# A change to a kernel

A Trainium2 kernel in Tile. Each change is traced through the code before it is run; then its result is given, and at the end why.

## The inputs

From the reference program:

~~~python
D_MODEL = 1024
BATCH = 1
SEQ = 512
DEPTH = 1
HEAD_DIM = 64
N_HEADS_FOX = 8
N_HEADS_MOBA = 8
FOX_WIDTH = N_HEADS_FOX * HEAD_DIM
MOBA_WIDTH = N_HEADS_MOBA * HEAD_DIM
MIX_WIDTH = FOX_WIDTH + MOBA_WIDTH
IN_WIDTH = 3 * FOX_WIDTH + 3 * MOBA_WIDTH + N_HEADS_FOX
Q_BLOCK = 128
MOBA_BLOCK = 256
MOBA_TOPK = 3
MOBA_Q_CHUNK = 64
NUM_BUCKETS = 32
MAX_DISTANCE = 128
N_EXPERTS = 32
TOP_K = 4
D_EXPERT = D_MODEL
SWIGLU_LIMIT = 7.0
SWIGLU_ALPHA = 1.702
EXPERT_ROW_BLOCK = 128
RMS_EPS = 1e-6
kernel_name = "hybrid_fox_moba_moe_block"
_drawn_inputs = setup_inputs
def setup_inputs(seed: int = 0) -> dict:
    key = jax.random.key(seed)
    ks = jax.random.split(key, 20)
    nrm = jax.random.normal
    f32 = jnp.float32
    return {
        "x": nrm(ks[0], (BATCH, SEQ, D_MODEL), f32),
        "c": nrm(ks[1], (BATCH, D_MODEL), f32),
        "w_ada": nrm(ks[2], (DEPTH, D_MODEL, 6 * D_MODEL), f32) * (0.5 * D_MODEL ** -0.5),
        "b_ada": nrm(ks[3], (DEPTH, 6 * D_MODEL), f32) * 0.01,
        "g_pre_mix": 1.0 + 0.05 * nrm(ks[4], (DEPTH, D_MODEL), f32),
        "g_post_mix": 1.0 + 0.05 * nrm(ks[5], (DEPTH, D_MODEL), f32),
        "w_in": nrm(ks[6], (DEPTH, D_MODEL, IN_WIDTH), f32) * D_MODEL ** -0.5,
        "b_forget": nrm(ks[7], (DEPTH, N_HEADS_FOX), f32) * 0.1,
        "rel_bias": nrm(ks[8], (NUM_BUCKETS, N_HEADS_MOBA), f32) * 0.5,
        "w_out": nrm(ks[9], (DEPTH, MIX_WIDTH, D_MODEL), f32) * MIX_WIDTH ** -0.5,
        "g_pre_ffn": 1.0 + 0.05 * nrm(ks[10], (DEPTH, D_MODEL), f32),
        "g_post_ffn": 1.0 + 0.05 * nrm(ks[11], (DEPTH, D_MODEL), f32),
        "w_router": nrm(ks[12], (DEPTH, D_MODEL, N_EXPERTS), f32) * D_MODEL ** -0.5,
        "b_router": nrm(ks[13], (DEPTH, N_EXPERTS), f32) * 0.01,
        "w_gate_up": nrm(ks[14], (DEPTH, N_EXPERTS, D_MODEL, 2 * D_EXPERT), f32) * D_MODEL ** -0.5,
        "b_gate_up": nrm(ks[15], (DEPTH, N_EXPERTS, 2 * D_EXPERT), f32) * 0.01,
        "w_down": nrm(ks[16], (DEPTH, N_EXPERTS, D_EXPERT, D_MODEL), f32) * D_EXPERT ** -0.5,
        "b_down": nrm(ks[17], (DEPTH, N_EXPERTS, D_MODEL), f32) * 0.01,
    }
def setup_inputs(seed=0):
    import zlib
    import numpy as np
    out = dict(_drawn_inputs(seed))
    spreads = {}
    factors = {'g_post_ffn': 3.962, 'b_router': 2.857, 'b_gate_up': 8.0, 'b_down': 8.0}
    for name, (base, spread) in spreads.items():
        noise = np.random.default_rng([zlib.crc32(name.encode()), seed]).standard_normal(out[name].shape)
        drawn = base * np.exp(spread * noise) if base else spread * noise
        out[name] = jnp.asarray(drawn.astype(out[name].dtype))
    for name, factor in factors.items():
        out[name] = (out[name] * factor).astype(out[name].dtype)
    return out
~~~

## The kernel

This version passes the check below. Parts that the changes do not touch are left out, as marked.

~~~python
import math
from contextlib import ExitStack
import numpy as np
import concourse.bacc as bacc
import concourse.bass as bass
import concourse.tile as tile
from concourse import mybir
from concourse.bass_utils import run_bass_kernel_spmd
F32 = mybir.dt.float32
F32R = mybir.dt.float32r
BF = mybir.dt.bfloat16
I32 = mybir.dt.int32
AF = mybir.ActivationFunctionType
OP = mybir.AluOpType
PSUM = bass.MemoryType.PSUM
S, D, NE = 512, 1024, 32
# ... lines 17 to 20 left out
RANK = [0] * NE
for _r, _p in enumerate(sorted(range(1, NE), key=lambda p: -CAP[p])):
    RANK[_p] = _r + 1
# ... lines 24 to 31 stand in the diff
    def __init__(self, nc):
        self.nc = nc
        self.pools = []
        self.srcs, self.tiles, self.where = [], {}, {}
# ... lines 36 to 38 left out
    def add(self, src, view):
        self.srcs.append((src, view))
        return len(self.srcs) - 1
# ... lines 42 to 48 left out
    def issue(self, most=1 << 30, eng=None):
        end = min(len(self.srcs), self.limit, self.issued + most)
        while self.issued < end:
# ... lines 52 to 60 left out
            self.tiles[self.issued] = v
            self.where[self.issued] = p
            self.issued += 1
    def take_in(self, i, tile, src):
        self.tiles[i] = tile
        self.nc.sync.dma_start(tile, src)
        self.where[i] = [None, 1, "", 1, True]
    def release(self, i, issue=True):
        self.where.pop(i)[3] -= 1
        del self.tiles[i]
        if issue:
            self.issue()
def kview(k):
    return lambda t: t.rearrange("p (k c) -> p k c", k=k)
def build(tc, io, dbg=None):
    nc = tc.nc
    with ExitStack() as ctx:
# ... lines 78 to 82 left out
        W = Loader(nc)
        W.add_pool(ring, 5, "raw")
        def wk(w, k0, nk, c0, ncol):
            return w[k0 * 128:(k0 + nk) * 128, c0:c0 + ncol].rearrange("(k p) c -> p k c", p=128)
        SH_M, SC_M, GT_M, SH_F, SC_F, GT_F = range(6)
        ada_ids, v_ids, qk_ids, wo_ids = {}, {}, {}, {}
        def add_ada(ch, half, kk):
            ada_ids[ch, half, kk] = W.add(wk(w_ada, 4 * kk, 4, ch * 1024 + half * 512, 512), kview(4))
        def add_v(g, half):
            v_ids[g, half] = W.add(wk(w_in, 4 * half, 4, 1024 + 1536 * g, 512), kview(4))
        def add_qk(q2, j):
            c0 = (0 if q2 < 2 else 1536) + 256 * (q2 % 2) + 512 * j
            qk_ids[q2, j] = W.add(wk(w_in, 0, 8, c0, 256), kview(8))
        def add_wo(k):
            wo_ids[k] = W.add(wk(w_out, 2 * k, 2, 0, 1024), kview(2))
        for q in range(4):
            for ch in (SC_M, SH_M):
                ada_ids[ch, q] = W.add(wk(w_ada, 0, 8, ch * 1024 + q * 256, 256), kview(8))
# ... lines 101 to 113 left out
                add_ada(ch, half, j)
        for k in range(4):
            add_wo(k)
# ... lines 117 to 130 stand in the diff
        def lazy_src(p, o):
            def src():
                if p not in sp_reg:
                    sp_reg[p] = expert_reg(p, mybir.EngineType.SP)
# ... lines 135 to 151 stand in the diff
        wsp = ph1.enter_context(tc.tile_pool(name="wsp", bufs=3))
        big = ph1.enter_context(tc.tile_pool(name="big", bufs=3))
        tri = big.tile([128, 512], F32, name="tri", tag="big", padded_shape=[128, 4096])
# ... lines 155 to 182 left out
        def rstd(ss, r):
# ... lines 184 to 186 left out
            nc.gpsimd.tensor_tensor(r, t, mh[:m].to_broadcast([m, n]), op=OP.pow)
# ... lines 188 to 193 left out
        selxd = tc.dram_tile([XSLOTS, NE], F32, name="selxd")
# ... lines 195 to 207 left out
        def mac_step(n=1):
            for _ in range(n):
                if not macs:
                    return
                ch, half, k = macs.pop(0)
                i = ada_ids[ch, half, k // 4]
                c = cond[:, k:k + 1]
                if k == 0:
                    mac[0] = long1.tile([128, 512], F32, name="acc", tag="acc", bufs=2)
                    nc.vector.tensor_scalar(mac[0], W.tiles[i][:, 0], c, None, op0=OP.mult)
                else:
                    nc.vector.scalar_tensor_tensor(mac[0], W.tiles[i][:, k % 4], c, mac[0], op0=OP.mult, op1=OP.add)
# ... lines 220 to 223 left out
        def ada_cols(psp, tag, bufs):
            while pend:
                ch, half, acc = pend.pop(0)
# ... lines 227 to 231 left out
        def split(raw, hi, lo, lo_eng=None):
            nc.scalar.activation(hi, raw, AF.Copy)
            (lo_eng or nc.gpsimd).tensor_tensor(lo, raw, hi.bitcast(F32), op=OP.subtract)
        wsplit = {}
        def qk_split(p, j):
            raw = W.tiles[qk_ids[p // 2, j]][:, :, 128 * (p % 2):128 * (p % 2) + 128]
            hi = wsp.tile([128, 8, 128], F32R, name="whi", tag="whi")
            lo = wsp.tile([128, 8, 128], F32R, name="wlo", tag="wlo")
            split(raw, hi, lo)
            if p % 2:
                W.release(qk_ids[p // 2, j])
            wsplit[p, j] = hi, lo
        with ExitStack() as st:
# ... lines 245 to 259 left out
            nc.sync.dma_start(bf_b, io["b_forget"].to_broadcast([128, 8]))
# ... lines 261 to 263 left out
            nc.sync.dma_start(br, io["b_router"].to_broadcast([128, 32]))
# ... lines 265 to 271 left out
            nc.scalar.activation(e, colT[:, 80:88], AF.Exp, scale=-1.0)
# ... lines 273 to 279 left out
            xT = big.tile([128, 8, 512], F32, name="xT", tag="big")
            junk = xT[:, 6:8].rearrange("p a b -> p (a b)")
            for t in range(4):
                nc.scalar.activation(junk, x_sb[:, t], AF.Square, accum_out=ss[:, t:t + 1])
                rstd(ss[:, t:t + 1], rs[:, t:t + 1])
                if t:
                    nc.scalar.activation(x_sb[:, t - 1], x_sb[:, t - 1], AF.Copy, scale=rs[:, t - 1:t])
            nc.scalar.activation(x_sb[:, 3], x_sb[:, 3], AF.Copy, scale=rs[:, 3:4])
            def x_transpose(k):
# ... lines 289 to 291 left out
                nc.scalar.activation(xT[:, k], px, AF.Copy)
            NPE = {SC_M: 3, SH_M: 2}
            aq, todo_q = {}, [(q, ch, k) for q in range(4) for ch in (SC_M, SH_M) for k in range(8 - NPE[ch])]
            def ada_macs(n):
                for _ in range(n):
                    q, ch, k = todo_q.pop(0)
                    if k == 0:
                        aq[q, ch] = xp.tile([128, 256], F32, name="accq", tag="accq", bufs=4)
                    a, w, c = aq[q, ch], W.tiles[ada_ids[ch, q]], cond[:, k:k + 1]
# ... lines 301 to 306 left out
            def ada_pool(q, ch):
                if not NPE[ch]:
                    return
                w = W.tiles[ada_ids[ch, q]]
                X = [128, 256]
                ts = xp.tile([128, 2, 256], F32, name="accp", tag="accp", bufs=2)
                for k in range(8 - NPE[ch], 8):
                    t = ts[:, k % 2]
                    nc.gpsimd.tensor_tensor(t, w[:, k], cond[:, k:k + 1].to_broadcast(X), op=OP.mult)
# ... lines 316 to 319 left out
            def ada_sums(q):
                ps = {}
                for ch in (SC_M, SH_M):
                    a = aq.pop((q, ch))
                    p = ps[ch] = ps1.tile([128, 2], F32, name="adaq", tag="adac", bufs=2)
                    parts = [aq.pop((q, ch, 1)), a] if NPE[ch] else [a]
# ... lines 326 to 345 left out
            def v_split(g, k, eng):
# ... lines 347 to 349 left out
                hi, lo = vsp[g, k // 2]
# ... lines 351 to 353 left out
            def v_mm(g, k):
                hi, lo = vsp[g, k // 2]
# ... lines 356 to 475 left out
        with ExitStack() as st:
# ... lines 477 to 481 left out
            def qk_proj(p, j):
                hi, lo = wsplit.pop((p, j))
# ... lines 484 to 612 left out
            def wo_split(k):
                if k < 3:
                    hi = wsp.tile([128, 1024], F32R, name="whi", tag="whi")
                    lo = wsp.tile([128, 1024], F32R, name="wlo", tag="wlo")
                elif k < 7:
                    if k == 3:
                        WO["t"] = long1.tile([128, 4, 2, 1024], F32R, name="hT", tag="hT")
                    hi, lo = WO["t"][:, k - 3, 0], WO["t"][:, k - 3, 1]
                else:
                    w = WO["w"]
                    hi, lo = w[:, 0:1024], w[:, 1024:2048]
# ... lines 624 to 633 left out
            def wo_mm(t, k, cs=(0, 1)):
# ... lines 635 to 637 left out
                hi, lo = WO[k]
# ... lines 639 to 670 left out
            for h in range(16):
# ... lines 672 to 703 left out
                if h == 10:
# ... lines 705 to 709 left out
                    nc.gpsimd.tensor_tensor(sw, wr, rowc[:, 2, :, None].to_broadcast([128, 8, 32]), op=OP.mult)
                    nc.vector.tensor_reduce(cst, sw.rearrange("p k e -> p e k"), axis=mybir.AxisListType.X, op=OP.add)
                if h == 11:
                    rows_out(0, 3, "T", 2)
                    pcs = ps2.tile([128, 32], F32, name="pcs", tag="T", bufs=2)
                    nc.tensor.matmul(pcs, ones.to_broadcast([128, 128]), cst, start=True, stop=True)
                    nc.vector.tensor_tensor(cst, pcs, br, op=OP.add)
                    nc.vector.tensor_tensor(wr, wr, rowc[:, 1, :, None].to_broadcast([128, 8, 32]), op=OP.mult)
# ... lines 718 to 730 left out
                if h == 3:
                    for t in range(5):
                        nc.sync.dma_start(accd[128 * t:128 * t + 128].rearrange("p (a b) -> p a b", b=128),
                                          zeros[:, None, :].to_broadcast([128, 8, 128]))
# ... lines 735 to 739 left out
        post = ctx.enter_context(tc.tile_pool(name="post", bufs=1, side="right", reuse_waits="tile"))
# ... lines 741 to 752 left out
        for b_ in range(1, NE + 1):
            if b_ == NE or CAP[b_] != CAP[a_] or RANK[b_] - b_ != RANK[a_] - a_:
# ... lines 755 to 770 left out
        nc.vector.tensor_copy(RT[:, :, :, 1], scol[:, 2:3, None].to_broadcast([128, 32, 4]))
# ... lines 772 to 779 left out
        oh = post.tile([128, 4, 4, 32], F32, name="oh")
        ag = post.tile([128, 4, 32], F32, name="ag")
# ... lines 782 to 784 left out
        with ExitStack() as st:
            pt_ = st.enter_context(tc.tile_pool(name="pt", bufs=1, side="right", reuse_waits="tile"))
# ... lines 787 to 789 left out
            def row_load(a):
                nc.sync.dma_start(rowb[:, a], rowd[a:a + 1].to_broadcast([128, 1024]))
            H = [slice(0, 512), slice(512, 1024)]
            xh = [long1.tile([128, 512], F32, name="acc", tag="acc", bufs=2) for _ in range(2)]
            rawt = pt_.tile([128, 2048], F32, name="rawt")
            xh = [rawt[:, H[0]], rawt[:, H[1]], pt_.tile([128, 512], F32, name="xh"), *xh]
# ... lines 796 to 808 left out
            def squares_x(t, c):
# ... lines 810 to 812 left out
                nc.vector.tensor_tensor_reduce(out=jb, in0=xt, in1=x, scale=1.0, scalar=0.0, op0=OP.mult, op1=OP.add,
                                               accum_out=ss[:, 2 + c:3 + c])
            def post_norm(t):
# ... lines 816 to 823 left out
                del SS[t], pso[t]
                xt = XP[:, t % 2]
                for c in range(2):
# ... lines 827 to 833 stand in the diff
                nc.vector.tensor_tensor(ss[:, 8:11], v[:, :, 0], v[:, :, 1], op=OP.add)
                nc.vector.tensor_scalar(ss[:, 8:9], ss[:, 8:9], 2.0, None, op0=OP.mult)
# ... lines 836 to 846 left out
            def norm_h(t):
# ... lines 848 to 853 left out
                if t < 2:
                    nc.scalar.activation(h2, xt, AF.Copy, scale=r[:, 1:2])
# ... lines 856 to 861 left out
            def post_T(t):
                xt, r = NR[t]
                hT2 = XP[:, 3].rearrange("p (k c) -> p k c", c=128)
                for c in range(2):
# ... lines 866 to 869 left out
                    nc.scalar.activation(hT2[:, 4 * c:4 * c + 4].rearrange("p a b -> p (a b)"), pt, AF.Copy)
# ... lines 871 to 878 left out
            def route_a(t):
                pl, r = pls.pop(t)
# ... lines 881 to 885 left out
                nc.vector.tensor_tensor(oh[:, t], iotaf[:, None, :32].to_broadcast([128, 4, 32]),
                                        i8[:, :4, None].to_broadcast([128, 4, 32]), op=OP.is_equal)
                with nc.allow_low_precision(reason="sums of 0s and one 1"):
                    nc.vector.tensor_reduce(At[:, t], oh[:, t].rearrange("p k e -> p e k"), axis=mybir.AxisListType.X,
# ... lines 890 to 896 left out
            def gate_exp():
                nc.vector.tensor_tensor(ge4, m8[:, :, 0:4], m8[:, :, 0:1].to_broadcast([128, 4, 4]), op=OP.subtract)
                nc.scalar.activation(ge4, ge4, AF.Exp)
            def gates():
                nc.vector.tensor_reduce(m8[:, :, 0], ge4, axis=mybir.AxisListType.X, op=OP.add)
                nc.vector.reciprocal(m8[:, :, 0], m8[:, :, 0])
                nc.vector.tensor_tensor(ge4, ge4, m8[:, :, 0:1].to_broadcast([128, 4, 4]), op=OP.mult)
                nc.vector.tensor_tensor(oh, oh, ge4[:, :, :, None].to_broadcast([128, 4, 4, 32]), op=OP.mult)
                nc.vector.tensor_reduce(ag, oh.rearrange("p t k e -> p t e k"), axis=mybir.AxisListType.X, op=OP.add)
                for j in range(3):
                    R = RT[:, :, :, 3 + j].rearrange("p e t -> p t e")
                    nc.vector.tensor_copy(R, ag)
                    if j < 2:
                        nc.vector.tensor_tensor(ag, ag, R, op=OP.subtract)
# ... lines 911 to 918 left out
            W.limit = moe_ids[1, 0]
# ... lines 920 to 957 left out
            mo1 = ctx.enter_context(tc.tile_pool(name="mo1", bufs=1, reuse_waits="tile"))
            bt = mo1.tile([96, 3072], BF, name="bt")
            nc.scalar.dma_start(bt, btd)
            xg = [mo1.tile([128, 1024], F32, name=f"xg{i}") for i in range(2)]
            nc.gpsimd.memset(xg[0], 0.0)
            def hi_lo(raw, rounded=True):
                hi = mo1.tile([128, 2048], F32R, name="mhi", tag="whi", bufs=4)
                lo = mo1.tile([128, 2048], F32R, name="mlo", tag="wlo", bufs=4)
                if rounded:
                    nc.scalar.activation(hi, raw, AF.Copy)
                return hi, lo
            def lo_part(eng, raw, hi, lo, a, b):
                eng.tensor_tensor(lo[:, a:b], raw[:, a:b], hi[:, a:b].bitcast(F32), op=OP.subtract)
            def first_raw(n):
                return W.tiles[moe_ids[0, n]].rearrange("p k c -> p (k c)")
# ... lines 973 to 975 left out
            W.release(moe_ids[0, 0], False)
# ... lines 977 to 989 left out
        mo = ctx.enter_context(tc.tile_pool(name="mo", bufs=2, reuse_waits="tile"))
        pm = ctx.enter_context(tc.tile_pool(name="pm", bufs=1, space=PSUM, reuse_waits="tile"))
        class Block:
            def __init__(self, weights, sel, tiles, whole=False):
                self.weights, self.sel, self.tiles, self.w = weights, sel, tiles, {}
                self.whole = whole
        class Tokens:
            def __init__(self, pos, R, slots, m=128, second=False, last=False, down="dn", whole=False):
                self.pos, self.R, self.slots, self.ps, self.a = pos, R, slots, {}, {}
                self.n, self.m, self.second = slots.shape[1], m, second
                self.side, self.last, self.down = self.n <= 64, last, "gu" if second else down
                self.whole = whole
        def stage_p(T, cols=slice(0, 6)):
            T.P = mo.tile([128, 4, 128], BF, name="P", tag="P")[:, :, :T.n]
            X = [128, 4, T.n]
            nc.vector.tensor_tensor(T.P, T.slots[:, None, :].to_broadcast(X), T.pos.to_broadcast(X), op=OP.is_equal)
            T.Rc = tokens_cols(T, cols)
        def tokens_cols(T, cols):
            R = mo.tile([128, 4, 6], BF, name="R", tag="R")
# ... lines 1009 to 1011 left out
        def slot_sums(T, R):
            n = R.shape[2]
            pr = pm.tile([128, 6], F32, name="pr", tag="tr", bufs=2)[:T.n, :n]
            for t in range(4):
                nc.tensor.matmul(pr, T.P[:, t], R[:, t], start=(t == 0), stop=(t == 3))
            sr = mo.tile([128, 6], F32, name="sr", tag="sr")[:T.n, :n]
            nc.vector.tensor_copy(sr, pr)
            return sr
        def stage_r(T, x):
            sr = slot_sums(T, T.Rc)
            T.g = mo.tile([128, 2], F32, name="g", tag="g", bufs=6)[:T.n]
            T.idx = mo.tile([128, 1], I32, name="idx", tag="idx", bufs=6)[:T.n]
# ... lines 1024 to 1034 left out
        def to_T(src, hi, lo):
            n, c = src.shape
            pt = pm.tile([128, 512], F32, name="ptr", tag="tr", bufs=2)
            pt = pt.rearrange("p (k n) -> p k n", n=n)[:, :c // 128]
            for k in range(c // 128):
                nc.tensor.transpose(pt[:, k], src[:, 128 * k:128 * k + 128], identf[:n, :n])
            nc.scalar.activation(hi, pt, AF.Copy)
            if lo is not None:
                nc.vector.tensor_tensor(lo, pt, hi.bitcast(F32), op=OP.subtract)
        class Parts:
            def __init__(self, t, n):
                self.side, self.whole = n <= 64, False
# ... lines 1047 to 1050 left out
            def halves(self, ks):
                return self.t[:, 0, ks], self.t[:, 1, ks]
            def mm(self, ps, kt, hi, lo, stop, start=False):
                if self.side:
                    x = self.both[:, kt]
                    p = [(x, hi), (x, lo)]
                else:
                    x, y = self.t[:, 0, kt], self.t[:, 1, kt]
                    p = [(x, hi), (x, lo), (y, hi)]
                for i, (x, w) in enumerate(p):
                    nc.tensor.matmul(ps, x, w, start=start and i == 0, stop=stop and i == len(p) - 1)
        class Whole:
            def __init__(self, t, n):
                self.whole = True
                self.t = t.rearrange("p a b -> p (a b)")[:, :8 * n].rearrange("p (k n) -> p k n", n=n)
            def halves(self, ks):
                return self.t[:, ks], None
            def mm(self, ps, kt, w):
                a = 64 * (kt % 2)
                nc.tensor.matmul(ps[a:a + 64], self.t[:, kt], w, start=kt < 2, stop=kt > 5)
        def parts_T(T, c, bufs):
            if T.whole:
                tag, X = (c + "Tn", [128, 16, 64]) if T.last and c == "a" else (c + "Tm", [128, 16, 128])
                return Whole(mo.tile(X, F32, name=c + "T", tag=tag, bufs=1 if tag == "aTn" else bufs), T.n)
            half = T.second or T.last and c == "a"
            X = [128, 16, 64 if half else 128]
            tag, bufs = (c + "Tn", 1) if half else (c + "Tm", bufs)
            return Parts(mo.tile(X, F32R, name=c + "T", tag=tag, bufs=bufs), T.n)
        def stage_x(T):
            T.xT = parts_T(T, "x", 2)
            m = 4 if T.n > 64 else 8
            for k in range(0, 8, m):
                to_T(T.x[:, 128 * k:128 * (k + m)], *T.xT.halves(slice(k, k + m)))
        def w_split(B, n):
            if B.whole:
                return
            raw, free = B.weights(n)
# ... lines 1088 to 1175 stand in the diff
        def position(p):
            def weights(n):
                i = moe_ids[p, n]
                return W.tiles[i].rearrange("p k c -> p (k c)"), lambda: W.release(i)
            return Block(weights, selb[:, p:p + 1], [], HALF[p])
        def tokens(p):
            e = expert_reg(p, mybir.EngineType.DVE) if p else 0
            es = bass.ds(e, 1) if p else slice(0, 1)
            pos = posT[:, es].rearrange("p a t -> p t a")
            R = RT[:, es].rearrange("p a t c -> p (a t) c")
            return [Tokens(pos, R, slot1[:, i:i + (64 if CAP[p] - i <= 64 else 128)], min(CAP[p] - i, 128), i > 0,
                           p == NE - 1, whole=HALF[p]) for i in range(0, CAP[p], 128)]
        def last_cols():
            T = blocks[NE - 1].tiles[0]
            for a in range(0, 128, 64):
                nc.vector.tensor_copy(last[a:a + T.m], T.g[:T.m, 0:1])
            p = T.pos[:, :, 0]
            nc.vector.tensor_scalar(keep, p, 0.0, None, op0=OP.is_equal)
            nc.vector.scalar_tensor_tensor(keep, p, float(T.m), keep, op0=OP.is_gt, op1=OP.add)
# ... lines 1195 to 1201 stand in the diff
            nc.vector.tensor_tensor(nx[:, 0:1], ncol[:, 0:1], nx[:, 0:1], op=OP.subtract)
            nc.vector.tensor_scalar(nx[:, 1:2], nx[:, 0:1], 0.0, None, op0=OP.is_gt)
            nc.vector.scalar_tensor_tensor(nx[:, 2:3], nx[:, 0:1], 128.0, nx[:, 1:2], op0=OP.is_gt, op1=OP.add)
            nc.vector.scalar_tensor_tensor(nx[:, 3:4], nx[:, 0:1], 256.0, nx[:, 2:3], op0=OP.is_gt, op1=OP.add)
            nc.vector.scalar_tensor_tensor(xb[:, 0:1], nx[:, 0:1], 384.0, nx[:, 3:4], op0=OP.is_gt, op1=OP.add)
            yield
            px = pm.tile([32, 3, 32], F32, name="px2", tag="tr", bufs=2)
# ... lines 1209 to 1215 stand in the diff
            jc = scol[0:32, 2:3]
            nc.vector.scalar_tensor_tensor(w, px[:, 2], 1.0 / 128, xs[:, 0], op0=OP.mult, op1=OP.subtract)
            nc.vector.tensor_scalar(w, w, jc, 128.0, op0=OP.add, op1=OP.mult)
            sel = mo.tile([32, 32], F32, name="selx", bufs=1)
            nc.vector.tensor_scalar(sel, xs[:, 0], jc, None, op0=OP.is_le)
            nc.vector.scalar_tensor_tensor(sel, xs[:, 1], jc, sel, op0=OP.is_gt, op1=OP.mult)
            nc.gpsimd.dma_start(selxd, sel)
            xv = mo.tile([32, 2], F32, name="xv", bufs=1)
            nc.vector.tensor_tensor(w, w, sel, op=OP.mult)
            nc.vector.tensor_reduce(xv[:, 0:1], w, axis=mybir.AxisListType.X, op=OP.add)
            nc.gpsimd.dma_start(m128d, xv[:, 0:1])
            nc.vector.tensor_tensor(w, iotaf[0:32], sel, op=OP.mult)
# ... lines 1228 to 1230 left out
            pe_ = pm.tile([1, 32], F32, name="pe", tag="tr", bufs=2)
# ... lines 1232 to 1234 left out
        blocks = [position(p) for p in range(NE)]
        last = mo.tile([128, 5], F32, name="last", bufs=1)
        last, keep = last[:, 0:1], last[:, 1:5]
        def prepare(p):
            blocks[p].tiles = tokens(p)
            for T in blocks[p].tiles:
                stage_p(T, slice(0, 6 if p else 3))
        def fetch(p):
            for T in blocks[p].tiles:
                x = xg[p % 2]
                if T.second:
                    x = mo.tile([128, 1024], F32, name="x2nd", tag="aTn", bufs=1)
# ... lines 1247 to 1253 stand in the diff
            nc.vector.tensor_scalar(less, key, ncol[:, 1:2], None, op0=OP.is_lt)
            pk = pm.tile([32, 1], F32, name="pk", tag="tr", bufs=2)
            nc.tensor.matmul(pk, less, onesb[:32, 0:1], start=True, stop=True)
            nc.vector.tensor_copy(ncol[:, 1:2], pk)
            nc.vector.tensor_scalar(onehot, rankr, ncol[:, 1:2], None, op0=OP.is_equal)
        def order():
            pk = pm.tile([96, 32], F32, name="pk", tag="tr", bufs=2)
            nc.tensor.matmul(pk, ecol.to_broadcast([32, 96]), onehot, start=True, stop=True)
# ... lines 1262 to 1265 left out
        def after(p, n, f, *a):
            later.setdefault((p, n), []).append((f, a))
        def each(f, p, *a):
            for T in blocks[p].tiles:
                f(T, *a)
        def parts(p, n, f, *a):
            at = seq.index((p, n))
            for k in range(3):
                def run(k=k):
                    for T in blocks[p].tiles:
                        for m in [k] if T.side and (p, n) != (NE - 2, 11) else [range(3), (), ()][k]:
                            f(T, *a, m)
                after(*seq[at + k], run)
        after(NE - 2, 8, last_cols)
# ... lines 1280 to 1293 stand in the diff
        split_to = 2
        prepare(0)
        fetch(0)
        W.issue(eng=nc.gpsimd)
        nc.vector.tensor_scalar(selb[:, 0:1], scol[0:96, 3:4], 0.0, None, op0=OP.is_equal)
        pc_ = pm.tile([32, 32], F32, name="pcnt", tag="tr", bufs=2)
# ... lines 1300 to 1302 left out
        pn = pm.tile([32, 1], F32, name="pn", tag="tr", bufs=2)
# ... lines 1304 to 1308 left out
        for n in (1, 2):
            lo_part(nc.vector, first_raw(n), *first[n], 0, LO_V)
            lo_part(nc.gpsimd, first_raw(n), *first[n], LO_V, 2048)
            W.release(moe_ids[0, n])
        nc.gpsimd.memset(xg[1], 0.0)
# ... lines 1314 to 1320 stand in the diff
            if i == 0:
                order()
# ... lines 1323 to 1339 stand in the diff
            if i in (16, 18, 22):
                next(further)
        gt = W.take(W.slot())[:, 0:1024]
        nc.sync.dma_start(gt, rowd[3:4].to_broadcast([128, 1024]))
        nreg = nc.values_load(nxt, min_val=0, max_val=XSLOTS - 1)
        with tc.For_i(0, nreg, 1) as xj:
            xe = nc.values_load(eid[0:1, bass.ds(xj, 1)], engines=(mybir.EngineType.SP,), min_val=0, max_val=NE - 1)
            row = selxd[bass.ds(xj, 1)]
            sb = mo.tile([128, 33], F32, name="sb", bufs=1)
            nc.sync.dma_start(sb[:, 0:32], row.to_broadcast([128, 32]))
            nc.sync.dma_start(sb[:, 32:33], m128d[bass.ds(xj, 1)].to_broadcast([128, 1]))
            sc = mo.tile([96, 1], F32, name="sc", bufs=1)
            for i in range(3):
                nc.sync.dma_start(sc[32 * i:32 * i + 32], row.rearrange("a b -> b a"))
            scr = mo.tile([96, 1], BF, name="scr", bufs=1)
            nc.vector.tensor_copy(scr, sc)
            sb4 = sb[:, 0:32, None].to_broadcast([128, 32, 4])
            px = mo.tile([128, 1, 4], F32, name="px", bufs=1)
            Rx = mo.tile([128, 4, 6], BF, name="Rx", bufs=1)
# ... lines 1359 to 1365 stand in the diff
                    nc.vector.tensor_copy(Rx[:, :, 2 + i], rx)
                else:
# ... lines 1368 to 1374 stand in the diff
            stage_p(T)
            stage_r(T, xg[0])
            for n in range(2):
                w_split(B, n)
            stage_x(T)
            for n in range(12):
                if n + 2 < 12:
                    w_split(B, n + 2)
                w_mm(B, n)
# ... lines 1384 to 1390 stand in the diff
        acc = [acc[t // 2][:, t % 2] for t in range(4)]
        rows = slice(0, blocks[NE - 1].tiles[0].m)
        T = blocks[NE - 1].tiles[0]
# ... lines 1394 to 1409 left out
        B = blocks[NE - 1]
        for f in END:
            f, n = f[0], int(f[1:])
            if f == "m":
                w_mm(B, n)
                for g, a in later.get((NE - 1, n), ()):
                    g(*a)
            elif f == "q":
                stats(n)
            elif f == "o":
                scaled(n)
# ... lines 1421 to 1427 stand in the diff
                elif f == "b":
                    nc.vector.scalar_tensor_tensor(z[rows, h], ps[rows], last[rows], z[rows, h], op0=OP.mult, op1=OP.add)
                elif f == "c":
# ... lines 1431 to 1439 left out
_SHAPES = {
    "x": (S, D), "rows": (88, 128), "w_ada": (D, 6 * D), "w_in": (D, 3080), "b_forget": (1, 8), "rel_bias": (32, 8),
    "w_out": (D, D), "w_router": (D, NE), "b_router": (1, NE), "w_gate_up": (NE, D, 2 * D), "w_down": (NE, D, D),
    "b_moe": (NE, 3 * D), "onehot": (33, 640),
# ... lines 1444 to 1470 left out
~~~

## The check

Each version is built for the chip and then run in the instruction-level simulator with its race detector on. The run must end, and the outputs must be finite and agree with the reference within bounds. A version can fail by a data race, a semaphore race, a deadlock, NaN or inf, wrong values, a read of memory that it has not written, or a refusal by the build. The simulator fills memory that was never written with NaN and refuses most reads of bytes that still belong to an earlier tile. Tile gives a tile its slot at its first write; tiles of one tag take their slots in the order in which the code first writes them, while other ready work may be reordered; a deadlock over slots is found when the kernel is built. The race detector takes semaphore waits and drains, with what follows from them, as order. Queue order serves between TensorE's matmuls and transposes, except in the row-tile case below; on another engine it does not order a compute instruction's write after an earlier compute instruction's read, whatever the distance. It also counts as data races, when nothing orders them, two engines on one PSUM bank and 32-partition quadrant, reads included; two matmuls from different row tiles of one tiling mode into one bank and quadrant; and two Pool instructions in which different Q7 cores both read or both write the same 16 partitions, the cores being counted from each operand's start partition. A wait on an engine's compute instruction covers its earlier compute instructions. Most reads of SBUF or PSUM bytes last written under another tensor's name are refused, padding included.

## Change 1, to the kernel above

~~~diff
--- before.py
+++ after.py
@@ -24,8 +24,6 @@
 HALF = [c <= 64 for c in CAP]
 LAST = 2
 END = 'm10 m11 q0 q1 o0 q2 o1 b1 q3 o2 b0 a0 o3 a1 c0 c1 z0'.split()
-LASTN = 9
-HK = {"e1": (31,8), "a0": 4, "a1": 2, "x": 9, "f": 1, "p": 5}
 C7 = 7.0 / (1.0 + math.exp(-1.702 * 7.0))
 NEG = -1e30
 class Loader:
@@ -117,14 +115,12 @@
             if k < 2:
                 add_ada(GT_F, 1, k)
         wg, wd = io["w_gate_up"], io["w_down"]
-        ORDER = [(j, kk, h) for j in range(2) for kk in range(2) for h in range(2)] + [(2, kk, 0) for kk in range(4)]
+        ORDER = [(q, kk) for q in range(3) for kk in range(4)]
         def expert_src(e, o):
-            j, kk, h = o
+            q, kk = o
             es = slice(e, e + 1) if isinstance(e, int) else bass.ds(e, 1)
-            if j < 2:
-                c = 1024 * h + 512 * j
-                return wg[es, 512 * kk:512 * kk + 512, c:c + 512].rearrange("a (k p) c -> p (a k) c", p=128)
-            return wd[es, 256 * kk:256 * kk + 256, :].rearrange("a (k p) c -> p (a k) c", p=128)
+            w, c = (wg, 1024 * q) if q < 2 else (wd, 0)
+            return w[es, 256 * kk:256 * kk + 256, c:c + 1024].rearrange("a (k p) c -> p (a k) c", p=128)
         def expert_reg(p, eng):
             return nc.values_load(perm[0:1, p:p + 1], engines=(eng,), min_val=0, max_val=NE - 1)
         sp_reg = {}
@@ -135,17 +131,16 @@
                 return expert_src(sp_reg[p], o)
             return src
         moe_ids = {}
-        seq = [(0, n) for n in range(12)] + [(1, n) for n in range(8)]
-        for p in range(2, NE):
-            n = 4 if p < NE - 1 else 8
-            seq += [(p, m) for m in range(n)] + [(p - 1, m) for m in range(8, 12)] + [(p, m) for m in range(n, 8)]
+        seq = [(0, n) for n in range(8)]
+        for p in range(1, NE):
+            seq += [(p, n) for n in range(8)] + [(p - 1, n) for n in range(8, 12)]
         seq += [(NE - 1, n) for n in range(8, 12)]
         for p, n in seq:
             o = ORDER[n]
             if p + n == 0:
                 moe_ids[0, 0] = -1
             else:
-                moe_ids[p, n] = W.add(lazy_src(p, o) if p else expert_src(0, o), kview(4 if o[0] < 2 else 2))
+                moe_ids[p, n] = W.add(lazy_src(p, o) if p else expert_src(0, o), kview(2))
         W.limit = moe_ids[0, 3]
         ph1 = ctx.enter_context(ExitStack())
         long1 = ph1.enter_context(tc.tile_pool(name="long1", bufs=1))
@@ -827,7 +822,7 @@
                     nc.vector.scalar_tensor_tensor(xt[:, H[c]], xt[:, H[c]], r[:, 0:1], xr.pop((t, c)), op0=OP.mult,
                                                    op1=OP.add)
                 if t == 0:
-                    W.take_in(moe_ids[0, 0], kview(4)(rawt), expert_src(0, ORDER[0]))
+                    W.take_in(moe_ids[0, 0], kview(2)(rawt), expert_src(0, ORDER[0]))
                 for n in ((), (5, 6), (7,), ())[t]:
                     x_load(n // 2, n % 2)
                 v = ss[:, 2:8].rearrange("p (a b) -> p a b", b=2)
@@ -1088,88 +1083,63 @@
             B.w[n] = hi_lo(raw)
             lo_part(nc.vector, raw, *B.w[n], 0, 2048)
             free()
-        def gu_bank(T, tag="gu"):
-            return pm.tile([128, 512], F32, name="gu", tag=tag, bufs=4 if tag == "gu" else 2)
-        def whole_mm(B, n):
-            j, kk, h = ORDER[n]
-            raw, free = B.weights(n)
-            T, = B.tiles
-            sel = B.sel.to_broadcast([96, T.n])
-            x, nk, nc_ = (T.xT, 4, 1) if j < 2 else (T.aT, 2, 2)
-            for c in range(nc_):
+        def banks(tag):
+            return pm.tile([128, 1024], F32, name="gu", tag=tag, bufs=2 if tag == "gu" else 1)
+        def w_mm(B, n):
+            q, kk = ORDER[n]
+            if B.whole:
+                raw, free = B.weights(n)
+            else:
+                hi, lo = B.w.pop(n)
+            for T in B.tiles:
                 if kk == 0:
-                    T.ps[j, c if j == 2 else h] = gu_bank(T, "gu" if j < 2 else T.down)
-                ps = T.ps[j, c if j == 2 else h]
-                o = 1024 * h + 512 * j if j < 2 else 2048 + 512 * c
-                for k in range(nk):
-                    a = 512 * k if j < 2 else 1024 * k + 512 * c
-                    x.mm(ps, nk * kk + k, raw[:, a:a + 512])
-                    if nk * kk + k == 1:
-                        nc.tensor.matmul(ps[:64], sel, bt[:, o:o + 512], start=False, stop=False)
-            free()
-        def w_mm(B, n):
-            if B.whole:
-                return whole_mm(B, n)
-            j, kk, h = ORDER[n]
-            hi, lo = B.w.pop(n)
-            for T in B.tiles:
+                    T.ps[q] = banks("gu" if q < 2 else T.down)
+                x = T.xT if q < 2 else T.aT
                 sel = B.sel.to_broadcast([96, T.n])
                 m = slice(0, 2 * T.n if T.side else T.n)
-                if j < 2:
-                    if kk == 0:
-                        T.ps[j, h] = gu_bank(T)
-                    ps = T.ps[j, h]
-                    for k in range(4):
-                        kt = 4 * kk + k
-                        cs = slice(512 * k, 512 * k + 512)
-                        T.xT.mm(ps[m], kt, hi[:, cs], lo[:, cs], kt == 7, kt == 0)
-                        if kt == 0:
-                            c = 1024 * h + 512 * j
-                            nc.tensor.matmul(ps[:T.n], sel, bt[:, c:c + 512], start=False, stop=False)
-                else:
-                    if kk == 0:
-                        for c in range(2):
-                            T.ps[2, c] = gu_bank(T, T.down)
-                    for k in range(2):
-                        kt = 2 * kk + k
-                        for c in range(2):
-                            cs = slice(1024 * k + 512 * c, 1024 * k + 512 * c + 512)
-                            T.aT.mm(T.ps[2, c][m], kt, hi[:, cs], lo[:, cs], kt == 7, kt == 0)
-                            if kt == 0:
-                                o = 2048 + 512 * c
-                                nc.tensor.matmul(T.ps[2, c][:T.n], sel, bt[:, o:o + 512], start=False, stop=False)
-        def summed(T, key, t, part):
+                for k, c in [(k, c) for c in range(2) for k in range(2)]:
+                    ps, kt = T.ps[q][:, 512 * c:512 * c + 512], 2 * kk + k
+                    cs = slice(1024 * k + 512 * c, 1024 * k + 512 * c + 512)
+                    if B.whole:
+                        x.mm(ps, kt, raw[:, cs])
+                    else:
+                        x.mm(ps[m], kt, hi[:, cs], lo[:, cs], kt == 7, kt == 0)
+                    if kt == 1:
+                        o = 1024 * q + 512 * c
+                        nc.tensor.matmul(ps[:T.n], sel, bt[:, o:o + 512], start=False, stop=False)
+            if B.whole:
+                free()
+        def summed(T, q, t, part):
             if not T.side:
-                return T.ps.pop(key)[:T.n] if part == 2 else None
+                return T.ps.pop(q)[:T.n] if part == 2 else None
             if part == 0:
-                nc.scalar.activation(t, T.ps[key][T.n:2 * T.n], AF.Copy)
+                nc.scalar.activation(t, T.ps[q][T.n:2 * T.n], AF.Copy)
             elif part == 1:
-                nc.vector.tensor_tensor(t, T.ps.pop(key)[:T.n], t, op=OP.add)
+                nc.vector.tensor_tensor(t, T.ps.pop(q)[:T.n], t, op=OP.add)
             return t
-        def swiglu(T, j, part):
+        def swiglu(T, q, part):
             if part == 0:
-                T.gl = [mo.tile([128, 512], F32, name=n, tag=n, bufs=1)[:T.n] for n in ("ge", "li")]
-            ge, li = T.gl
-            g = summed(T, (j, 0), ge, part)
-            l = summed(T, (j, 1), li, part)
-            if part == 2:
-                nc.scalar.activation(ge, g, AF.Gelu_apprx_sigmoid)
-                nc.vector.tensor_scalar(li, l, -6.0, 8.0, op0=OP.max, op1=OP.min)
-                T.a[j] = mo.tile([128, 512], F32, name="a", tag="a")[:T.n]
-                nc.vector.scalar_tensor_tensor(T.a[j], ge, C7, li, op0=OP.min, op1=OP.mult)
-        def act_T(T, j):
-            if j == 0:
-                T.aT = parts_T(T, "a", 1)
-            to_T(T.a.pop(j), *T.aT.halves(slice(4 * j, 4 * j + 4)))
+                T.a[q] = mo.tile([128, 1024], F32, name=("ge", "li")[q], tag=("ge", "li")[q], bufs=2 - q)[:T.n]
+            t = T.a[q]
+            v = summed(T, q, t, part)
+            if part < 2:
+                return
+            if q == 0:
+                nc.scalar.activation(t, v, AF.Gelu_apprx_sigmoid)
+            else:
+                nc.vector.tensor_scalar(t, v, -6.0, 8.0, op0=OP.max, op1=OP.min)
+                nc.vector.scalar_tensor_tensor(T.a[0], T.a[0], C7, T.a.pop(1), op0=OP.min, op1=OP.mult)
+        def act_T(T):
+            T.aT = parts_T(T, "a", 1)
+            a, m = T.a.pop(0), 4 if T.n > 64 else 8
+            for k in range(0, 8, m):
+                to_T(a[:, 128 * k:128 * (k + m)], *T.aT.halves(slice(k, k + m)))
         def finish(T, part):
             if part == 0:
-                T.y = mo.tile([128, 1024], F32, name="y", tag="aTn" if T.second else "y", bufs=1)[:T.n]
-            for c in range(2):
-                yc = T.y[:, 512 * c:512 * c + 512]
-                y = summed(T, (2, c), yc, part)
-                if part == 2:
-                    nc.scalar.activation(yc, y, AF.Copy, scale=T.g[:, 0:1])
+                T.y = mo.tile([128, 1024], F32, name="y", tag="aTn" if T.second else "li", bufs=1)[:T.n]
+            y = summed(T, 2, T.y, part)
             if part == 2:
+                nc.scalar.activation(T.y, y, AF.Copy, scale=T.g[:, 0:1])
                 idx = bass.IndirectOffsetOnAxis(ap=T.idx[:T.m, :1], axis=0)
                 nc.gpsimd.indirect_dma_start(out=accd, out_offset=idx, in_=T.y[:T.m], in_offset=None, bounds_check=S + 127, oob_is_err=True,
                                              compute_op=OP.add)
@@ -1195,7 +1165,7 @@
         def further_blocks():
             nx = mo.tile([32, 4], F32, name="nx", bufs=1)
             xb = mo.tile([32, 2], BF, name="xb", bufs=1)
-            w = mo.tile([32, 32], F32, name="xw", tag="ge", bufs=1)
+            w = oh[0:32, 0, 0]
             nc.vector.tensor_tensor(w, onehot, capr, op=OP.mult)
             nc.vector.tensor_reduce(nx[:, 0:1], w, axis=mybir.AxisListType.X, op=OP.add)
             nc.vector.tensor_copy(xb[:, 1:2], nx[:, 0:1])
@@ -1209,7 +1179,7 @@
             nc.tensor.matmul(px[:, 0], xb[:, 0:1].to_broadcast([32, 32]), strictb[:32, :32], start=True, stop=True)
             nc.tensor.matmul(px[:, 1], xb[:, 0:1].to_broadcast([32, 32]), identb[:32, :32], start=True, stop=True)
             nc.tensor.matmul(px[:, 2], xb[:, 1:2].to_broadcast([32, 32]), identb[:32, :32], start=True, stop=True)
-            xs = mo.tile([32, 2, 32], F32, name="xs", tag="a")
+            xs = ag[0:32, 0:2]
             nc.vector.tensor_copy(xs[:, 0], px[:, 0])
             nc.vector.tensor_tensor(xs[:, 1], xs[:, 0], px[:, 1], op=OP.add)
             nc.vector.tensor_copy(nxt, xs[0:1, 1, 31:32])
@@ -1247,7 +1217,7 @@
                     nc.gpsimd.memset(x[:T.n], 0.0)
                 stage_r(T, x)
         def order_rank():
-            key = mo.tile([32, 32], F32, name="key", tag="ge", bufs=1)
+            key = mo.tile([32, 32], F32, name="key", tag="ge", bufs=2)
             nc.vector.scalar_tensor_tensor(key, cnt, 32.0, keyb[:, 0:32], op0=OP.mult, op1=OP.add)
             nc.vector.scalar_tensor_tensor(ncol[:, 1:2], ncol[:, 0:1], 32.0, keyb[:, 32:33], op0=OP.mult, op1=OP.add)
             less = mo.tile([32, 32], BF, name="less", tag="li", bufs=1)
@@ -1280,14 +1250,13 @@
         for p in range(NE):
             parts(p, 3, swiglu, 0)
             parts(p, 7, swiglu, 1)
-            after(p, (HK["a0"] if p < NE - 1 else 6) if p > 1 else 5, each, act_T, p, 0)
-            after(*((p + 1, HK["a1"]) if 0 < p < NE - 1 else HK["e1"] if p else (p, 8)), each, act_T, p, 1)
+            after(*((p + 1, 1) if p + 1 < NE else (p - 1, 11)), each, act_T, p)
             if p + 1 < NE:
-                after(*((p - 1, HK["x"]) if p > 1 else (p, 10 - 7 * p)), each, stage_x, p + 1)
+                after(p, 5 if p else 6, each, stage_x, p + 1)
             if p and p + 2 < NE:
-                after(p, HK["f"], fetch, p + 2)
+                after(p, 1, fetch, p + 2)
             if p + 3 < NE:
-                after(p, HK["p"] if p else 11, prepare, p + 3)
+                after(p, 5 if p else 6, prepare, p + 3)
             if p + 1 < NE:
                 parts(p, 11, finish)
         AHEAD = 3
@@ -1314,7 +1283,7 @@
         blocks[0].w = first
         stage_x(blocks[0].tiles[0])
         for i, (p, n) in enumerate(seq[:-LAST]):
-            while split_to < min(i + (AHEAD if i < len(seq) - LASTN else 1), len(seq) - LAST - 1):
+            while split_to < min(i + AHEAD, len(seq) - LAST - 1):
                 split_to += 1
                 w_split(blocks[seq[split_to][0]], seq[split_to][1])
             w_mm(blocks[p], n)
@@ -1323,17 +1292,16 @@
                 W.limit = len(W.srcs)
                 W.issue()
             if i == 1:
+                prepare(1)
+            if i == 2:
+                fetch(1)
                 gates()
-            if i == 4:
-                prepare(1)
-            if i == 8:
+            if i == 3:
                 T = blocks[0].tiles[0]
                 gate(T, slot_sums(T, tokens_cols(T, slice(3, 6))))
+            if i == 4:
+                prepare(2)
             if i == 5:
-                fetch(1)
-            if i == 9:
-                prepare(2)
-            if i == 10:
                 fetch(2)
             for f, a in later.get((p, n), ()):
                 f(*a)
@@ -1359,7 +1327,7 @@
             rx = mo.tile([128, 4], F32, name="rx", bufs=1)
             nc.vector.tensor_copy(Rx[:, :, 0:3], RT[:, 0, :, 0:3])
             for i, v in enumerate((posT, *(RT[:, :, :, 3 + i] for i in range(3)))):
-                w3 = mo.tile([128, 32, 4], F32, name="w3", tag="a")
+                w3 = mo.tile([128, 32, 4], F32, name="w3", tag="li", bufs=1)
                 nc.vector.tensor_tensor(w3, v, sb4, op=OP.mult)
                 nc.vector.tensor_reduce(rx, w3.rearrange("p e t -> p t e"), axis=mybir.AxisListType.X, op=OP.add)
                 if i:
@@ -1368,7 +1336,7 @@
                     nc.vector.tensor_scalar(px[:, 0], rx, sb[:, 32:33], None, op0=OP.subtract)
             def xw(n):
                 t = mo1.tile([128, 2048], F32, name="xraw", tag="whi", bufs=4)
-                nc.sync.dma_start(kview(4 if n < 8 else 2)(t), expert_src(xe, ORDER[n]))
+                nc.sync.dma_start(kview(2)(t), expert_src(xe, ORDER[n]))
                 return t, lambda: None
             T = Tokens(px.rearrange("p a t -> p t a"), Rx, slot1[:, 0:128], down="gu")
             B = Block(xw, scr, [T])
@@ -1384,7 +1352,8 @@
                 if n == 3 or n == 7:
                     for m in range(3):
                         swiglu(T, n // 4, m)
-                    act_T(T, n // 4)
+                if n == 7:
+                    act_T(T)
             for m in range(3):
                 finish(T, m)
         acc = [W.take(W.slot()).rearrange("p (a b) -> p a b", a=2) for _ in range(2)]
@@ -1421,7 +1390,7 @@
             elif f in "abc":
                 c = n
                 h = slice(512 * c, 512 * c + 512)
-                ps = T.ps[2, c]
+                ps = T.ps[2][:, h]
                 up = slice(T.n, T.n + T.m)
                 if f == "a":
                     nc.scalar.activation(zy[rows, h], ps[up], AF.Copy, scale=last[up])
~~~

### Trace

1. The diff, hunk by hunk:
   - Constants: `LASTN` and `HK` are removed.
   - `ORDER` becomes `(q, kk)`: gate, up, down, four loads each of 256 rows by 1024 columns.
   - `seq`: (0,0..7), then for each p its eight steps followed by (p-1, 8..11). Loads and `take_in` use `kview(2)`.
   - `banks`: one [128,1024] PSUM tile, tag `gu` bufs 2, otherwise bufs 1. `whole_mm` is merged into `w_mm`, and the bias matmul sits at `kt == 1`.
   - `summed`, `swiglu`, `act_T`, `finish`: 1024 wide, tags `ge` (2) and `li` (1). Tags `a` and `y` go.
   - `further_blocks`: `w` and `xs` become views of `oh` and `ag`.
   - `order_rank`: `key` uses tag `ge` with bufs 2.
   - Hooks: `act_T` and `stage_x` move, and so does `prepare` for p = 0.
   - Main loop: `AHEAD` is constant, and `gates`, `prepare(1)`, `fetch(1)`, `prepare(2)`, `fetch(2)` and the position-0 gate move.
   - For_i block: `w3` uses tag `li`, and there is one `act_T` at n = 7. The END reads `T.ps[2][:, h]`.

2. Weight indexing. For q=1, kk=3 the source is rows 768..1023 and columns 1024..2047 of `wg`, viewed as 2 × 1024 = 2048 values per partition. In `w_mm`, k=1, c=1 gives `cs` = 1536..2047 and kt = 7, so x block 7 meets rows 896..1023. The bias offset `1024 * q + 512 * c` is 1536 for up, c=1; the old `1024 * h + 512 * j` also gave 1536 for h=1, j=1. Down gives 2048 and 2560, as before. The indexing agrees.

3. PSUM space. A [128,1024] F32 tile is 4096 bytes, two banks. `gu` 2 × 2 + `dn` 1 × 2 + `tr` 2 × 1 = 8 banks, which is exactly the eight in the Trainium skill's PSUM page. Each matmul writes a 512-column slice, so one bank.

4. Does the moved bias spoil accumulation? For Parts, only kt=0 has start; kt=1 and the bias on `ps[:T.n]` add after it. For Whole, kt=0 starts partitions 0..63 and kt=1 starts 64..127. The page says the start clears a bank by the quadrants written, so the second start leaves the lower two quadrants alone. The bias with T.n = 64 then lands on the started lower half, and the last kt of each half has stop. The halves are different column tiles in different quadrants. This closes.

5. Could `gu` with two slots deadlock? With one token tile, q=0 holds one slot and q=1 the other. `swiglu` 0 frees the first after (p,3), or two trips later for a side tile. With two token tiles, q=0 fills both slots, and the up matmuls wait for `swiglu` reads that need only finished gate matmuls. No cycle is visible. The CAP values are in left-out lines, so the number of second tiles is unknown.

6. SBUF tags. T.a[0] in `ge` lives from (p,3) to `act_T` after (p+1,1); the next pair starts at (p+1,3). T.a[1] in `li` is last read by the product in `swiglu` 1. `T.y` of p-1 is first written after (p-1,11), three or more steps later than (p,7). `aTm` is written after (p+1,1) and the earlier `aT` was last read at (p-1,11), the step just before (p+1,0). For the last position, `act_T` follows (NE-2,11), after its side parts at (NE-2,8) and (NE-2,9). Order holds.

7. `swiglu` values: gate goes through `Gelu_apprx_sigmoid` into T.a[0]; up is clamped to -6..8 in T.a[1]; the product takes `min(T.a[0], C7)` times that. The algebra equals the old one. The PSUM reads span two banks in one instruction, which the skill's errata page allows on trn2.

8. `oh[0:32, 0, 0]` is [32,32] and `ag[0:32, 0:2]` is [32,2,32]. Printed reads of both end inside `gates()`, while `next(further)` runs at i = 16, 18, 22. Each view is written before its reads, under the same tile name. This closes.

9. The first trips of the main loop, where the hooks moved:
   - i=0: `w_mm(blocks[0], 0)`, then `order()`.
   - i=1: `prepare(1)`.
   - i=2: `fetch(1)`, then `gates()`.
   - i=3: the position-0 gate from columns 3..5.
   - i=4 and i=5: `prepare(2)` and `fetch(2)`.

   Does `prepare(1)` need anything that `gates()` produces?

10. `prepare(p)` calls `stage_p(T, slice(0, 6 if p else 3))`. For p=1 the columns are 0..5, and `T.Rc = tokens_cols(T, cols)` takes them from `R = RT[:, es]...`. Columns 3, 4 and 5 of `RT` are written by `R = RT[:, :, :, 3 + j].rearrange(...)` and `nc.vector.tensor_copy(R, ag)` inside `gates()`. Position 0 avoids them at first by `slice(0, 3)` and takes `slice(3, 6)` at i=3, after `gates()`. Position 1 has no such split.

11. Does the copy perhaps happen later? Lines 1009 to 1011 of `tokens_cols` are left out. Even if they deferred the read, `fetch(1)` calls `stage_r`, which runs `slot_sums(T, T.Rc)` with `nc.tensor.matmul(pr, T.P[:, t], R[:, t], ...)`, and `fetch(1)` precedes `gates()` in the i == 2 branch. In the old loop `gates()` stood at i=1 and `prepare(1)` at i=4, so the order was write then read. Now it is read then write. Tile orders accesses as the code lists them, so the later write waits for the earlier read instead of supplying it.

12. Is there another writer of columns 3..5? The printed code fills `RT[:, :, :, 1]` from `scol`; nearby lines are left out. Nothing printed fills the gate columns before `gates()`, and calling `gates()` twice would rescale `ge4`, so an earlier call is unlikely. If left-out lines zeroed `RT`, position 1 would get zero gates, giving wrong values.

13. How the bad read shows. If `RT` lies in pool `post`, as `oh` and `ag` do, that pool opens on the right side after earlier phases have used SBUF, so bytes of columns 3..5 not yet written would belong to an earlier tile and the read is refused. If those bytes were never used, they are NaN.

14. Remaining places: `w3` takes `li` four times in turn and is consumed each time; the For_i block's `act_T` follows both `swiglu` calls; the END slices `T.ps[2][:, h]` with `h` = `512 * c`, matching the writes. No further fault is visible.

15. Weighing: the early read of the `RT` gate columns by position 1 is certain on every schedule and comes near the start of the expert loop. The likeliest form is a refused read of unwritten or stale bytes; NaN comes next, then wrong values if `RT` was cleared. A pass would need an unseen writer of the real gates.

Verdict before the run: it reads memory that it has not written, or goes out of bounds (chance of passing: 5 in 100).

### Result

The version read memory that it had not written, or went out of bounds.

~~~text
RuntimeError: Attempt to read data for sbuf tensor RT_2728 (id: 303) accessed memory that's potentially conflicting with
  - yp_2595 (line 597, 
~~~

## Trying a fix

Steps 10 and 11 found this fault, and step 13 its form: `RT_2728` is read where the bytes still belong to `yp_2595` (line 597; the message is cut there). A repair must put `gates()` before `prepare(1)`, the first reader of columns 3 to 5.

~~~diff
--- before.py
+++ after.py
@@ -1293,8 +1293,8 @@
                 W.issue()
             if i == 1:
+                gates()
                 prepare(1)
             if i == 2:
                 fetch(1)
-                gates()
             if i == 3:
                 T = blocks[0].tiles[0]
~~~

`gates()` returns to i = 1, its place before the change, and writes all three gate columns before `prepare(1)` or `fetch(1)` touches them. The move allocates no tile. The risk left is a fault the early stop hid: second token tiles share the single `aTn` slot among `x2nd`, `aT` and `y` under the moved hooks, with two `tr` slots, and the CAP values are not printed. A pass is more likely than not. Chance of passing: 76 in 100.

The patched version passed the check.

The pass confirms that with `gates()` before `prepare(1)` position 1 reads written gate columns, and that the sharing of `aTn`, which the forecast feared, stops neither the build nor the run, so far as the `CAP` values, which are not printed, give second tiles; the patched version was not run on a chip. The "must" before the patch was too strict: by the printed code position 1 could also take `slice(0, 3)` first and columns 3 to 5 after `gates()`, as position 0 does (not run). The patch cures the fault and gives up only the change's placing of `prepare(1)` and `fetch(1)` ahead of `gates()`. The other moved hooks stay. No other printed place needs the mend.

## Why change 1 failed

The rule comes from the stated check, which refuses most reads of bytes that still belong to an earlier tile, and from step 11: Tile keeps a read before a write to the same bytes that the code lists later. Before the change, `gates()` at `i == 1` stood ahead of `prepare(1)` at `i == 4`. By the code a chip would be harmed too: leftover bytes would become position 1's gates, which scale `T.y` before the scatter-add (not run).

The trace in hindsight. Steps 10 and 11 decided it, and they hold. Step 5 is false in a detail: it has a side tile's first `gu` slot freed two trips after (p,3), but its last PSUM read is the `T.ps.pop(q)` of part 1 in `summed`, one trip after (p,3); part 2 reads only SBUF. That detail does not change step 5's conclusion. Recounted: eight PSUM banks in step 3 and offset 1536 in step 2. The result settles step 13's choice: the read was refused before any NaN or wrong value could show. It also ends step 12's doubt about an earlier writer of the gate columns. Step 5 rested on the left-out `CAP` values, and steps 10 to 13 on left-out lines in `tokens_cols` and around `RT`; step 12's second-call argument was a guess, and it names the wrong tensor: a second `gates()` would find `ge4` already summing to 1 and leave it the same but for rounding, while `oh` would be multiplied by the gates again. The trace named no second fault, and the pass of the patched version shows none that this check catches.

To carry over. When calls such as `prepare` and `gates` are moved in a hand-ordered loop, list the columns each reads and writes, and check that every column's writer precedes its first reader in code order, since Tile does not move a later write ahead of an earlier read.
